# A change to a kernel

A Trainium2 kernel in Tile. Each change is traced through the code before it is run; then its result is given, and at the end why.

## The inputs

From the reference program:

~~~python
D_MODEL = 1024
BATCH = 1
SEQ = 256
DEPTH = 1
N_HEADS = 8
QK_NOPE_DIM = 64
QK_ROPE_DIM = 32
V_HEAD_DIM = 64
Q_LORA_RANK = 384
KV_LORA_RANK = 256
ROPE_BASE = 10000.0
Q_BLOCK = 128
QK_DIM = QK_NOPE_DIM + QK_ROPE_DIM
ATTN_WIDTH = N_HEADS * V_HEAD_DIM
CONV_CHANNELS = 512
CONV_KERNEL = 31
N_GROUPS = 4
EXPERTS_PER_GROUP = 8
TOP_K_IN_GROUP = 2
D_EXPERT = 128
EPS = 1e-6
SPLIT_POINTS = tuple(int(v) for v in np.cumsum([Q_LORA_RANK, KV_LORA_RANK, QK_ROPE_DIM, 2 * CONV_CHANNELS]))
IN_COLS = Q_LORA_RANK + KV_LORA_RANK + QK_ROPE_DIM + 2 * CONV_CHANNELS + 2 * D_MODEL
DEPTH_2 = 2
CHUNK = 64
N_MIXERS = 2
GDN_QK_HEADS = 8
GDN_V_HEADS = 16
GDN_HEAD_DIM = 128
GDN_QK_WIDTH = GDN_QK_HEADS * GDN_HEAD_DIM
GDN_V_WIDTH = GDN_V_HEADS * GDN_HEAD_DIM
GDN_CONV_CH = 2 * GDN_QK_WIDTH + GDN_V_WIDTH
GDN_IN_WIDTH = GDN_CONV_CH + GDN_V_WIDTH + 2 * GDN_V_HEADS
CONV_WIDTH = 4
FOX_HEADS = 16
FOX_HEAD_DIM = 64
FOX_WIDTH = FOX_HEADS * FOX_HEAD_DIM
def setup_inputs(seed=0):
    out = dict(first_inputs(seed))
    for name, value in second_inputs(seed + 1).items():
        if name != "x":
            out[name + "_2"] = value
    return out
def setup_inputs(seed=0):
    import zlib
    import numpy as np
    out = dict(_drawn_inputs(seed))
    spreads = {}
    factors = {'ada_b': 3.096,
     'norm1_g': 8.0,
     'norm2_g': 5.966,
     'q_norm_g': 8.0,
     'kv_norm_g': 8.0,
     'conv_b': 8.0,
     'conv_ln_g': 8.0,
     'conv_ln_b': 8.0,
     'router_group_b': 8.0,
     'router_expert_b': 8.0,
     'final_norm_g': 2.706,
     'ada_b_2': 3.192,
     'a_norm_w_2': 3.118,
     'b_qn_w_2': 8.0,
     'b_kn_w_2': 8.0,
     'b_f_bias_2': 27.64}
    for name, (base, spread) in spreads.items():
        noise = np.random.default_rng([zlib.crc32(name.encode()), seed]).standard_normal(out[name].shape)
        drawn = base * np.exp(spread * noise) if base else spread * noise
        out[name] = __import__('jax').numpy.asarray(drawn.astype(out[name].dtype))
    for name, factor in factors.items():
        out[name] = (out[name] * factor).astype(out[name].dtype)
    return out
~~~

## The kernel

This version passes the check below. Parts that the changes do not touch are left out, as marked.

~~~python
import math
from contextlib import ExitStack
from types import SimpleNamespace
import numpy as np
import concourse.bacc as bacc
import concourse.bass as bass
import concourse.tile as tile
from concourse import mybir
from concourse.bass_utils import run_bass_kernel_spmd
F = mybir.dt.float32
R = mybir.dt.float32r
B16 = mybir.dt.bfloat16
# ... lines 13 to 25 left out
    def __init__(self, load, body, split=True):
        self.load, self.body, self.split = load, body, split
# ... lines 28 to 110 left out
        while self.q and (j is None or j in self.q):
# ... lines 112 to 116 left out
class Kern:
    def __init__(self, tc, ctx, inp, out, taps=None):
        self.tc, self.nc, self.ctx, self.inp, self.out, self.taps = tc, tc.nc, ctx, inp, out, taps
        self.const = ctx.enter_context(tc.tile_pool(name="const", bufs=1))
        self.wp = ctx.enter_context(tc.tile_pool(name="weights", bufs=1))
        self.sm = ctx.enter_context(tc.tile_pool(name="small", bufs=2))
# ... lines 123 to 125 left out
        self.NR, self.NH = 4, 4
        self.feed = Feed()
    def tap(self, name, ap, rearr=None):
        if self.taps is None or name not in self.taps:
# ... lines 130 to 139 left out
    def constants(self):
        nc, c = self.nc, self.const
        jp = c.tile([128, 128], F, name="jp")
        nc.gpsimd.iota(jp, pattern=[[1, 128]], base=0, channel_multiplier=-1,
# ... lines 144 to 163 left out
        nc.gpsimd.iota(pid, pattern=[[0, 1]], base=0, channel_multiplier=1)
# ... lines 165 to 174 left out
    def vec_load(self, rows_list):
        nc = self.nc
        n = sum(r.shape[0] for r in rows_list)
        raw = self.sm.tile([n, 128], F, name="vecraw", bufs=2)
        o = 0
        for r in rows_list:
            nc.sync.dma_start(raw[o:o + r.shape[0], :], r)
            o += r.shape[0]
        return raw
    def vec_turn(self, raw, name):
        nc = self.nc
        n = raw.shape[0]
        p = self.ptp()
        nc.tensor.transpose(p[:, :n], raw, self.ident[:n, :n])
# ... lines 189 to 191 left out
    def wdma(self, w2d, k0, kn, n0, n):
        raw = self.wp.tile([128, 2048], F, name="raw", bufs=self.NR)
        v = raw[:, :kn * n].rearrange("p (k n) -> p k n", k=kn)
# ... lines 195 to 197 left out
    def split(self, src, pool, name, shape, **kw):
        nc = self.nc
        hi = pool.tile(shape, R, name=name + "_hi", **kw)
        lo = pool.tile(shape, R, name=name + "_lo", **kw)
# ... lines 202 to 204 left out
    def wpieces(self, w2d, ka, kb, n0, n, hl=None):
# ... lines 206 to 216 left out
        def hi(pc, v, ks, i):
            if i == 0:
                kn = pc[1]
                pair = hl() if hl else [self.wp.tile([128, 2048], R, name="hl", bufs=self.NH) for _ in range(2)]
# ... lines 221 to 234 left out
    def gemm_tok_g(self, h, ko, w2d, n0, n, evac, psum=None):
# ... lines 236 to 239 left out
        def body():
            nc, pieces = self.nc, st["pc"]
            hh, hl = h
# ... lines 243 to 250 left out
            for t, (k0, kn, whi, wlo) in order:
                for k in range(kn):
                    kk = k0 + k
                    a = hh[:, kk, t * 128:(t + 1) * 128]
                    b = hl[:, kk, t * 128:(t + 1) * 128]
# ... lines 256 to 270 left out
    def gemm_wide(self, h, ko, w2d, n0, evac, n=256, step=8):
        pts = []
        def make(ka, kb):
# ... lines 274 to 277 left out
            def body():
# ... lines 279 to 281 left out
                hh, hl = h
                (k0, kn, whi, wlo), = st["pc"]
                cost = 0.0
                for t in range(2):
                    for k in range(kn):
                        kk = k0 + k
                        a = hh[:, kk, t * 128:(t + 1) * 128]
                        b = hl[:, kk, t * 128:(t + 1) * 128]
# ... lines 290 to 301 left out
    def gemm_tok_m(self, h, ko, w2d, n0, n, evac, i0):
# ... lines 303 to 306 left out
        def body():
            (_, _, whi, wlo), = st["pc"]
            hh, hl = h
            for i in range(n // 256):
                p = self.pmm().rearrange("p (t n) -> p t n", t=2)
                sl = slice(256 * i, 256 * i + 256)
                for t in range(2):
                    for k in range(ko):
                        a, b = [o[:, k, t * 128:(t + 1) * 128] for o in (hh, hl)]
# ... lines 316 to 322 left out
    def gemm_parts(self, h, ko, w2d, n0, evac, parts, hl=None):
        st, pts = {}, {}
        def make(i, ts, ka, kb):
            def load():
                if i:
                    return []
                st["pc"], todo = self.wpieces(w2d, 0, ko, n0, 256, hl)
# ... lines 330 to 347 left out
    def gemm_feat_g(self, h, ko, w2d, n0, n, evac):
# ... lines 349 to 352 left out
        def body():
            nc, pieces = self.nc, st["pc"]
            hh, hl = h
            cost = 0.0
            for bp in range(n // 256):
                p = self.pmm().rearrange("p (b t) -> p b t", b=2)
                for b in range(2):
                    c0 = bp * 256 + b * 128
                    for k0, kn, whi, wlo in pieces:
                        for k in range(kn):
                            kk = k0 + k
                            wa, wb = whi[:, k, c0:c0 + 128], wlo[:, k, c0:c0 + 128]
                            nc.tensor.matmul(p[:, b, :], wa, hh[:, kk, :], start=kk == 0, stop=False)
                            nc.tensor.matmul(p[:, b, :], wa, hl[:, kk, :], start=False, stop=False)
# ... lines 367 to 385 left out
    def ada_load(self, w2d, ci, early=False, tiles=None):
        wv = w2d.rearrange("(p j) n -> p j n", j=8)
        out = []
        for hf in range(2):
            if tiles:
                raw = tiles[hf]
            elif early and hf:
                raw = self.wp.tile([128, 2048], F, name="rawh", tag="hl", bufs=self.NH)
            else:
                raw = self.wp.tile([128, 2048], F, name="raw", bufs=self.NR)
            v = raw.rearrange("p (j n) -> p j n", j=4)
# ... lines 397 to 421 left out
        return Job(load, body, split=False)
# ... lines 423 to 507 left out
    def to_feat(self, xn, ko, pool, name, a, b=None, keep=False, tags=None, **kw):
        def kws(i):
            return dict(tag=tags[i], bufs=1) if tags else kw
        hi = pool.tile([128, ko, 256], R, name=name + "_hi", **kws(0))
        lo = pool.tile([128, ko, 256], R, name=name + "_lo", **kws(1))
# ... lines 513 to 569 left out
    def rope_tables(self, keep, pos):
# ... lines 571 to 574 left out
        for nm, src, n in (("c", pc, 2), ("r", prow, 256)):
            if n == 2:
                hi_i, lo_i = [pool.tile([128, 2], I32, name=f"p{i}") for i in "hl"]
                hi_f, lo_f = [pool.tile([128, 2], F, name=f"pf{i}") for i in "hl"]
# ... lines 579 to 648 left out
    def block1a(self):
        nc, tc, inp, feed = self.nc, self.tc, self.inp, self.feed
        const = self.const
        with tc.tile_pool(name="p1", bufs=1) as pool, tc.manual_schedule(engines=MANUAL):
# ... lines 653 to 665 left out
            h = (U("h_hi", "H0", 8, 256, dt=R), U("h_lo", "H1", 8, 256, dt=R))
# ... lines 667 to 728 left out
    def block1_rest(self, pool, U, x, h, crep, ql, kvl, qss, kss, gq, gk, vraw, craw):
# ... lines 730 to 767 left out
        def latent_done(dst):
# ... lines 769 to 771 left out
            t_ = [U(f"{nm}T_{i}", tags[1 + i], ko, 256, dt=R) for i in range(2)]
# ... lines 773 to 797 left out
        for n, c0 in (("b2s", 3072), ("sc2s", 4096)):
            nc.sync.dma_start(bst[n], inp["ada_b"][0, c0:c0 + 1024].rearrange("(p j) -> p j", j=8))
        def rope(dst, src, nh):
            c, s = [a[:, :, None, :].to_broadcast([128, 2, nh, 16]) for a in (self.cos, self.sin)]
            x1, x2 = src[:, :, :, 0:16], src[:, :, :, 16:32]
            t_ = [pool.tile([128, 2, 8, 16], F, name="rp", bufs=4)[:, :, :nh] for _ in range(4)]
            for t, a, b, eng in zip(t_, (x1, x2, x2, x1), (c, s, c, s), (nc.vector, nc.vector, nc.gpsimd, nc.gpsimd)):
# ... lines 805 to 843 left out
        ah = U("ah", "T1", 4, 256, dt=R)
        al = U("al", "T2", 4, 256, dt=R)
# ... lines 846 to 865 left out
        yh = U("yh", "H0", 8, 256, dt=R)
        yl = U("yl", "H1", 8, 256, dt=R)
        uh = U("u_hi", "T4", 4, 256, dt=R)
        ul = U("u_lo", "T5", 4, 256, dt=R)
# ... lines 870 to 928 left out
        def silu(b):
            nc.scalar.activation(cv[:, b, :], cv[:, b, :], AF.Silu, scale=lng[:, b:b + 1], bias=lnb[:, b:b + 1])
        def parts():
            for b in range(4):
                nc.scalar.activation(uh[:, b, :], cv[:, b, :], AF.Copy)
                nc.vector.tensor_sub(ul[:, b, :], cv[:, b, :], uh[:, b, :].bitcast(F))
        feed.later(lambda: [silu(b) for b in range(4)], 1.2)
        feed.later(parts, 2.4)
        feed.chain((0.0, lambda: rowd.append(self.row_put(cols["gt1"]))), (6.0, lambda: self.row_get(rowd[0], gt1)))
        feed.finish(two[1])
        feed.drain()
        feed.finish()
        self.tap("x1", x)
    def attend(self, pool, n, kd, qk_of, turned, mask, full, scale, v_of, group, step, need=None):
        nc, ident = self.nc, self.ident
        st = [{} for _ in range(n)]
        rs = pool.tile([128, n // 4, 2, 4], F, name="rsum")
        nks = [128 * full, 256]
        pairs = [(kt, t) for kt in range(2) for t in range(2) if 128 * kt < nks[t]]
        def turn(hd):
            if need:
                need(hd)
            qk = pool.tile([kd, 2, 256], F, name="qkT", bufs=3)
            p = self.ptp()[:kd, :].rearrange("p (a t) -> p a t", a=2)
            for t in range(2):
                for a, src in enumerate(qk_of(t, hd)):
                    nc.tensor.transpose(p[:, a, t * 128:(t + 1) * 128], src, ident)
            turned(hd, qk, p)
            st[hd]["qk"] = qk
        def score(hd):
            qk = st[hd]["qk"]
            s = self.ptp().rearrange("p (t k) -> p t k", t=2)
            for t in range(2):
                m, c0 = mask(t)
                nc.tensor.matmul(s[:, t, :nks[t]], qk[:, 0, t * 128:(t + 1) * 128], qk[:, 1, :nks[t]],
                                 start=True, stop=False)
                nc.tensor.matmul(s[:, t, c0:c0 + m.shape[-1]], self.identb, m, start=False, stop=True)
            nb = self.sm.tile([128, 2], F, name="snb", bufs=6)
            P = st[hd]["P"] = pool.tile([128, 2, 256], F, name="P", bufs=3)
            if nks[0] == 256:
                nc.vector.reduce_max(nb, s, axis=AX.X)
            else:
                for t in range(2):
                    nc.vector.reduce_max(nb[:, t:t + 1], s[:, t, :nks[t]], axis=AX.X)
            nc.vector.tensor_scalar(nb, nb, -scale, None, op0=OP.mult)
            for t in range(2):
                nc.scalar.activation(P[:, t, :nks[t]], s[:, t, :nks[t]], AF.Exp, scale=scale, bias=nb[:, t:t + 1],
                                     accum_out=rs[:, hd // 4, t, hd % 4:hd % 4 + 1])
        def pturn(hd):
            P = st[hd]["P"]
            pt = self.ptp().rearrange("p (k q) -> p k q", k=2)
            for kt, t in pairs:
                nc.tensor.transpose(pt[:, kt, t * 128:(t + 1) * 128], P[:, t, kt * 128:(kt + 1) * 128], ident)
            PT = pool.tile([128, 2, 256], F, name="PT", bufs=2)
            if full == 2:
                nc.scalar.activation(PT, pt, AF.Copy)
            else:
                nc.scalar.activation(PT[:, 0, :], pt[:, 0, :], AF.Copy)
                nc.vector.tensor_copy(PT[:, 1, 128:], pt[:, 1, 128:])
            st[hd]["PT"] = PT
        def weigh(hd):
            i, j = hd // 4, hd % 4
            if j == 0:
                st[hd]["po"] = self.ptp().rearrange("p (t h d) -> p t h d", t=2, h=4)
            po, PT = st[4 * i]["po"], st[hd]["PT"]
            for t in range(2):
                kts = range(nks[t] // 128)
                for kt in kts:
                    nc.tensor.matmul(po[:, t, j], PT[:, kt, t * 128:(t + 1) * 128], v_of(kt, hd),
                                     start=kt == 0, stop=kt == kts[-1])
            if j == 3:
                group(i, po, rs[:, i])
        self.staged(n, (turn, score, pturn, weigh), step)
    def staged(self, n, stages, us):
        m = len(stages)
        for r in range(n + m - 1):
            for j in range(m):
# ... lines 1006 to 1011 stand in the diff
        nc = self.nc
        M = 32 * nt
        pg = self.ptp()[:, :256]
        for k in range(8):
            for s in range(nt):
                nc.tensor.matmul(pg[32 * s:32 * s + 32, :], xs[:, k, c0 + 32 * s:c0 + 32 * s + 32],
                                 gu[s][:, :, k * 128:(k + 1) * 128], start=k == 0, stop=k == 7)
        sg = pool.tile([128, 128], F, name="esg", bufs=2)
        nc.scalar.activation(sg[:M], pg[:M, 0:128], AF.Silu)
        hid = pool.tile([128, 128], F, name="ehid", bufs=2)
        nc.vector.scalar_tensor_tensor(hid[:M], pg[:M, 128:256], wslot[:M], sg[:M], op0=OP.mult, op1=OP.mult)
        return hid
    def ffn2(self, pool, nt, hid, dn):
        nc = self.nc
        M = 32 * nt
        pt = self.ptp()
        nc.tensor.transpose(pt[:, :M], hid[:M, :], self.ident[:M, :M])
        hT = pool.tile([128, 128], F, name="ehT", bufs=2)
        nc.vector.tensor_copy(hT[:, :M], pt[:, :M])
        out = []
        for n in range(2):
            py = self.pmm()
            sl = slice(n * 512, (n + 1) * 512)
            for s in range(nt):
                nc.tensor.matmul(py[32 * s:32 * s + 32, :], hT[:, 32 * s:32 * s + 32], dn[s][:, sl],
                                 start=True, stop=True)
            ys = pool.tile([128, 512], F, name="eys", bufs=1)
            yh = pool.tile([128, 512], R, name="eyh", bufs=2)
            yl = pool.tile([128, 512], R, name="eyl", bufs=2)
            nc.vector.tensor_mul(ys[:M], py[:M], self.gt2[:M, sl])
            nc.scalar.activation(yh[:M], ys[:M], AF.Copy)
            nc.vector.tensor_sub(yl[:M], ys[:M], yh[:M].bitcast(F))
            out.append((yh, yl))
        return out
    def ffn3(self, nt, ys, acc, first, last, PT):
        nc = self.nc
        M = 32 * nt
        for n in range(2):
            yh, yl = ys[n]
            for t in range(2):
                w = PT[:M, t * 128:(t + 1) * 128]
                nc.tensor.matmul(acc[t][n], w, yh[:M], start=first, stop=False)
                nc.tensor.matmul(acc[t][n], w, yl[:M], start=False, stop=last)
    def one_hots(self, pool, iota, c0, n, slot, wk, x=""):
        nc = self.nc
        w, bufs = (n, 1) if x else (256, 2)
        pw = pool.tile([128, 2, w], F, name="pw" + x, bufs=bufs)[:, :, :n]
        pf = pool.tile([128, 2, w], R, name="pf" + x, bufs=bufs)[:, :, :n]
        tmp = pool.tile([128, 2, 256], F, name="pwt", bufs=1)[:, :, :n]
        rel = pool.tile([128, 2, 2], F, name="relslot", bufs=2)
        for i in range(2):
            nc.vector.tensor_scalar(rel[:, i, :], slot[i], -float(c0), None, op0=OP.add)
        for t in range(2):
            nc.vector.tensor_scalar(pw[:, t, :], iota[:, :n], rel[:, 0, t:t + 1], wk[0][:, t:t + 1],
                                    op0=OP.is_equal, op1=OP.mult)
            nc.gpsimd.tensor_scalar(tmp[:, t, :], iota[:, :n], rel[:, 1, t:t + 1], wk[1][:, t:t + 1],
                                    op0=OP.is_equal, op1=OP.mult)
            nc.vector.tensor_add(pw[:, t, :], pw[:, t, :], tmp[:, t, :])
            nc.vector.tensor_scalar(pf[:, t, :], pw[:, t, :], 0.0, None, op0=OP.is_gt)
        return pw, pf
    def slot_side(self, pool, pw, c0, m, PT, wslot):
        nc = self.nc
        p = self.ptp()[:, :256]
        for t in range(2):
            nc.tensor.transpose(p[:m, t * 128:(t + 1) * 128], pw[:, t, c0:c0 + m], self.ident)
        jk = pool.tile([128, 256], B16, name="ptj", bufs=2)
        nc.scalar.activation(jk[:m], p[:m], AF.Copy, accum_out=wslot[:m])
        nc.vector.tensor_scalar(PT[:m], p[:m], 0.0, None, op0=OP.is_gt)
    def gather(self, xh, pf, c0, n, xs):
        nc = self.nc
        for j in range(8):
            p = self.ptp()[:, :n]
            i = 0
            for t in range(2):
                for src in xh:
                    nc.tensor.matmul(p, src[:, t, j::8], pf[:, t, c0:c0 + n], start=i == 0, stop=i == 3)
                    i += 1
            nc.scalar.activation(xs[:, j, :n], p, AF.Identity, scale=self.a2s[:, j:j + 1],
                                 bias=self.b2s[:, j:j + 1])
    def dyn_index(self, pool, j, tag):
        nc = self.nc
        ind = pool.tile([128, 32], F, name="dind" + tag)
        nc.vector.tensor_scalar(ind, self.obase, float(j), None, op0=OP.is_le)
        i2 = pool.tile([128, 32], F, name="dind2" + tag)
        nc.vector.scalar_tensor_tensor(i2, self.oend, float(j), ind, op0=OP.is_gt, op1=OP.mult)
        r = pool.tile([128, 2], F, name="dr" + tag)
        nc.vector.tensor_mul(ind, i2, self.eio)
        nc.vector.reduce_sum(r[:, 0:1], ind, axis=AX.X)
        nc.vector.reduce_sum(r[:, 1:2], i2, axis=AX.X)
        nc.vector.tensor_scalar(r[:, 0:1], r[:, 0:1], 128.0, self.pidf, op0=OP.mult, op1=OP.add)
        nc.vector.tensor_scalar(r[:, 1:2], r[:, 1:2], -65536.0, 65536.0, op0=OP.mult, op1=OP.add)
# ... lines 1103 to 1111 stand in the diff
        uv = inp["expert_w_up"].rearrange("l g e (p j) f -> (l g e p) (j f)", j=8)
        dv = inp["expert_w_down"].rearrange("l g e f d -> (l g e f) d")
        for j, idx in enumerate(idxs):
            for dst, src in ((gu[j][:, 0, :], gv), (gu[j][:, 1, :], uv), (dd[:, j, :], dv)):
# ... lines 1116 to 1122 stand in the diff
        nc.sync.dma_start(self.g2s, inp["norm2_g"][0].rearrange("(p j) -> p j", j=8))
        self.rw = c.tile([128, 8, 36], F, name="rw")
        nc.sync.dma_start(self.rw[:, :, 0:32], inp["router_expert_w"][0].rearrange("(k p) n -> p k n", p=128))
        nc.sync.dma_start(self.rw[:, :, 32:36], inp["router_group_w"][0].rearrange("(k p) n -> p k n", p=128))
        self.rb = c.tile([128, 36], F, name="rb")
        nc.sync.dma_start(self.rb[:, 0:32], bcast(inp["router_expert_b"][0], 128))
        nc.sync.dma_start(self.rb[:, 32:36], bcast(inp["router_group_b"][0], 128))
    def moe(self, x):
        nc, tc, inp, feed = self.nc, self.tc, self.inp, self.feed
# ... lines 1132 to 1148 stand in the diff
                e = etile()
                if s < 4:
                    nc.sync.dma_start(e[:, 0, :], gate[4 * q + s])
                    nc.sync.dma_start(e[:, 1, :], up[4 * q + s])
                else:
                    s2 = 4 * q + 2 * (s - 4)
                    nc.sync.dma_start(e, down[s2:s2 + 2].rearrange("e f d -> f e d"))
                loaded[i] = e
            def quad(q):
                for i in range(6 * q, 6 * q + 6):
                    if i not in loaded:
                        eload(i)
# ... lines 1161 to 1170 stand in the diff
            self.eio = iota[:, 0:32]
            es = T("es", 32)
            nc.vector.tensor_scalar(es, self.eio, 32.0, None, op0=OP.mult)
            rev = T("rev", 8)
            nc.vector.tensor_scalar(rev, iota[:, 0:8], -1.0, 8.0, op0=OP.mult, op1=OP.add)
            m2 = self.mod2
            a2 = T("a2", 8)
            self.a2s = T("a2s", 8)
            b2, self.b2s = m2["b2"], m2["b2s"]
            nc.vector.scalar_tensor_tensor(a2, m2["sc2"], 1.0, self.g2, op0=OP.add, op1=OP.mult)
            nc.vector.scalar_tensor_tensor(self.a2s, m2["sc2s"], 1.0, self.g2s, op0=OP.add, op1=OP.mult)
            with tc.manual_schedule(engines={ET.PE}):
                r = self.rstd_parts(self.ssq4, 1024)
                xn = self.scaled(x, r, pool.tile([128, 2, 1024], F, name="xn2", tag="xs", bufs=2))
                h2 = pool.tile([128, 8, 256], F, name="h2", tag="xs", bufs=2)
                lg = T("lg", 2, 36)
                for k0 in range(0, 8, 2):
                    p = self.feat_t(xn, k0)
                    for k in range(2):
                        kk = k0 + k
                        if k == 0:
                            nc.scalar.activation(h2[:, kk, :], p[:, k, :], AF.Identity, scale=a2[:, kk:kk + 1],
                                                 bias=b2[:, kk:kk + 1])
                        else:
                            nc.vector.tensor_scalar(h2[:, kk, :], p[:, k, :], a2[:, kk:kk + 1], b2[:, kk:kk + 1],
                                                    op0=OP.mult, op1=OP.add)
                self.row_get(self.row_put(m2["gt2"]), self.gt2)
                for t in range(2):
                    p = self.ptp()[:, :36]
                    for k in range(8):
                        nc.tensor.matmul(p, h2[:, k, t * 128:(t + 1) * 128], self.rw[:, k, :],
                                         start=k == 0, stop=k == 7)
                    nc.vector.tensor_add(lg[:, t, :], p, self.rb)
                self.tap("lg", lg)
                nc.scalar.activation(xh[0], xn, AF.Copy)
                def first_max(src, m, n, name):
                    eq = T(name + "q", 2, n)
                    nc.vector.tensor_tensor(eq, src, m[:, :, None].to_broadcast([128, 2, n]), OP.is_equal)
                    rv = rev[:, None, 0:n].to_broadcast([128, 2, n])
                    nc.vector.tensor_mul(eq, eq, rv)
                    mr = T(name + "r", 2)
                    nc.vector.reduce_max(mr, eq, axis=AX.X)
                    oh = T(name, 2, n)
                    nc.vector.tensor_tensor(oh, rv, mr[:, :, None].to_broadcast([128, 2, n]), OP.is_equal)
                    return oh
                gl = lg[:, :, 32:36]
                gm = T("gm", 2)
                nc.vector.reduce_max(gm, gl, axis=AX.X)
                ge = T("ge", 2, 4)
                nc.vector.tensor_tensor(ge, gl, gm[:, :, None].to_broadcast([128, 2, 4]), OP.subtract)
                nc.scalar.activation(ge, ge, AF.Exp)
                gs = T("gs", 2)
                ohg = first_max(gl, gm, 4, "ohg")
                lm = T("lm", 2, 4, 8)
                ev4 = lg[:, :, 0:32].rearrange("p t (g e) -> p t g e", g=4)
                es_ = T("esel", 2, 8)
                for t in range(2):
                    nc.vector.tensor_tensor(lm[:, t], ev4[:, t], ohg[:, t, :, None].to_broadcast([128, 4, 8]),
                                            OP.mult)
                    nc.vector.reduce_sum(es_[:, t], lm[:, t].rearrange("p g e -> p e g"), axis=AX.X)
                m1 = T("m1", 2)
                nc.vector.reduce_max(m1, es_, axis=AX.X)
                oh1 = first_max(es_, m1, 8, "oh1")
                e2 = T("e2", 2, 8)
                nc.vector.scalar_tensor_tensor(e2, oh1, NEG, es_, op0=OP.mult, op1=OP.add)
                mx2 = T("mx2", 2)
                nc.vector.reduce_max(mx2, e2, axis=AX.X)
                dd = T("dd", 2)
                nc.vector.tensor_sub(dd, mx2, m1)
                nc.scalar.activation(dd, dd, AF.Exp)
                oh2 = first_max(e2, mx2, 8, "oh2")
                o32 = [T(f"o32{i}", 2, 4, 8) for i in range(2)]
                for t in range(2):
                    for i, oh in enumerate((oh1, oh2)):
                        nc.vector.tensor_tensor(o32[i][:, t], ohg[:, t, :, None].to_broadcast([128, 4, 8]),
                                                oh[:, t, None, :].to_broadcast([128, 4, 8]), OP.mult)
                of = [o.rearrange("p t g e -> p t (g e)") for o in o32]
                mm = T("mm2", 2, 32, dt=B16)
                nc.vector.tensor_add(mm, of[0], of[1])
                nc.vector.reduce_sum(gs, ge, axis=AX.X)
                den = T("den", 2)
                nc.vector.scalar_tensor_tensor(den, dd, 1.0, gs, op0=OP.add, op1=OP.mult)
                w1 = T("w1", 2)
                nc.vector.reciprocal(w1, den)
                w2 = T("w2", 2)
                nc.vector.tensor_mul(w2, w1, dd)
                wk = [w1, w2]
                pr = self.ptp()
                rk = pr[:, 0:64].rearrange("p (t e) -> p t e", t=2)
                cnt_ = pr[:, 64:96]
                nc.tensor.matmul(cnt_, self.onesb, mm[:, 0], start=True, stop=False)
                nc.tensor.matmul(cnt_, self.onesb, mm[:, 1], start=False, stop=True)
                nc.tensor.matmul(rk[:, 0], self.tribf, mm[:, 0], start=True, stop=True)
                nc.tensor.matmul(rk[:, 1], self.onesb, mm[:, 0], start=True, stop=False)
                nc.tensor.matmul(rk[:, 1], self.tribf, mm[:, 1], start=False, stop=True)
                ci = T("ci", 32, dt=I32)
                nc.vector.tensor_scalar(ci, cnt_, 31.0, None, op0=OP.add)
                nc.vector.tensor_scalar(ci, ci, 5, None, op0=OP.arith_shift_right)
                nov = T("nov", 32)
                nc.vector.tensor_copy(nov, ci)
                nc.vector.tensor_scalar(nov, nov, -1.0, 0.0, op0=OP.add, op1=OP.max)
                cs = [T("csa", 32), T("csb", 32)]
                nc.vector.tensor_copy(cs[0], nov)
                for i, sh_ in enumerate((1, 2, 4, 8, 16)):
                    a, b = cs[i % 2], cs[1 - i % 2]
                    nc.vector.tensor_add(b[:, sh_:], a[:, sh_:], a[:, :32 - sh_])
                    nc.vector.tensor_copy(b[:, :sh_], a[:, :sh_])
                self.oend = cs[1]
                self.obase = T("obase", 32)
                nc.vector.tensor_sub(self.obase, self.oend, nov)
                tot = T("tot", 1, dt=I32)
                nc.vector.tensor_copy(tot, self.oend[:, 31:32])
                diff = T("diff", 32)
                nc.vector.tensor_scalar(diff, self.obase, 32.0, 992.0, op0=OP.mult, op1=OP.add)
                nc.vector.tensor_sub(diff, diff, es)
                slot_e = T("slote", 2, 32)
                for t in range(2):
                    nc.vector.scalar_tensor_tensor(slot_e[:, t], rk[:, t], 32.0, diff, op0=OP.is_ge, op1=OP.mult)
                    nc.vector.tensor_add(slot_e[:, t], slot_e[:, t], rk[:, t])
                    nc.vector.tensor_add(slot_e[:, t], slot_e[:, t], es)
                slots = []
                for i in range(2):
                    pr_ = T(f"sp{i}", 2, 32)
                    nc.vector.tensor_mul(pr_, of[i], slot_e)
                    s_ = T(f"sk{i}", 2)
                    nc.vector.reduce_sum(s_, pr_, axis=AX.X)
                    slots.append(s_)
                nc.vector.tensor_sub(xh[1], xn, xh[0].bitcast(F))
                hot = {0: self.one_hots(pool, iota, 0, 256, slots, wk)}
                didx = [self.dyn_index(pool, j, f"d{j}") for j in range(2)]
                feed.finish()
# ... lines 1302 to 1320 stand in the diff
                        nc.vector.tensor_add(x[:, t, sl], acc2[t][n], x[:, t, sl])
            with tc.manual_schedule(engines={ET.PE}):
                acc = [[self.pmm(), self.ptp()] for _ in range(2)]
                wslot = T("wslot", 9)
                order = [0, 1, 2, 3, 4, 5, 8, 6, 7]
                st = {q: {} for q in order}
                xs = {}
                def prep(i):
# ... lines 1329 to 1335 stand in the diff
                        n = 256 if q < 8 else 64
                        c0 = 128 * q
                        if q:
                            hot[q] = self.one_hots(pool, iota, c0, n, slots, wk)
                        xs[q // 2] = pool.tile([128, 8, 256], F, name="xs", bufs=2)
                        self.gather(xh, hot[q][1], 0, n, xs[q // 2])
                    m = 128 if q < 8 else 64
                    s["PT"] = pool.tile([128, 256], R, name="PTs", bufs=4)
                    self.slot_side(pool, hot[q - q % 2][0], 128 * (q % 2), m, s["PT"], wslot[:, q:q + 1])
                def s1(i):
                    q = order[i]
                    s = st[q]
                    s["nt"] = 4 if q < 8 else 2
                    s["hid"] = self.ffn1(pool, s["nt"], xs[q // 2], 128 * (q % 2), s["w"][0], wslot[:, q:q + 1])
                def s2(i):
                    s = st[order[i]]
                    s["y"] = self.ffn2(pool, s["nt"], s["hid"], s["w"][1])
                def s3(i):
                    q = order[i]
                    s = st[q]
                    self.ffn3(s["nt"], s["y"], acc, i == 0, i == 8, s["PT"])
                self.staged(9, (prep, s1, s2, s3), 0)
        return acc
    def join(self, U, acc, x, mid=None):
        nc = self.nc
        gf = U("gfin", "M0", 1024)
        nc.sync.dma_start(gf, bcast(self.inp["final_norm_g"], 128))
        ss = self.sm.tile([128, 2, 2, 2], F, name="jss", bufs=1)
        xg = U("xg", "P0", 2, 1024)
        junk = U("jjunk", "M1", 2, 1024, dt=B16)
        order = [(t, n) for n in range(2) for t in range(2)]
        for t, n in order:
            sl = slice(512 * n, 512 * n + 512)
            nc.vector.tensor_add(x[:, t, sl], acc[t][n], x[:, t, sl])
            eng = nc.gpsimd if n == 0 else nc.vector
            eng.tensor_tensor(xg[:, t, sl], x[:, t, sl], gf[:, sl], OP.mult)
            nc.scalar.activation(junk[:, 0, sl], x[:, t, sl], AF.Square, accum_out=ss[:, 0, t, n:n + 1])
        if mid:
            mid()
        for t, n in order:
            sl = slice(512 * n, 512 * n + 512)
            nc.scalar.activation(junk[:, 1, sl], xg[:, t, sl], AF.Square, accum_out=ss[:, 1, t, n:n + 1])
        if mid:
            mid()
        sq = self.sm.tile([128, 2, 2], F, name="jsq", bufs=1)
        nc.vector.tensor_add(sq, ss[:, :, :, 0], ss[:, :, :, 1])
        r1 = self.rstd(sq[:, 0, :], 1.0 / 1024, 2)
        if mid:
            mid()
        r12 = self.sm.tile([128, 2], F, name="jr", bufs=1)
        nc.gpsimd.tensor_tensor(r12, r1, r1, OP.mult)
        nc.gpsimd.tensor_tensor(r12, r12, sq[:, 1, :], OP.mult)
        r2 = self.rstd(r12, 1.0 / 1024, 2)
        nc.gpsimd.tensor_tensor(r2, r2, r1, OP.mult)
        xn = self.scaled(xg, r2, U("xn", "P1", 2, 1024))
        def resid():
            for t in range(2):
                nc.vector.tensor_scalar(x[:, t, :], xg[:, t, :], r1[:, t:t + 1], None, op0=OP.mult)
        self.feed.later(resid, 3.0)
        return xn
    def softplus_g(self, x, t):
        nc = self.nc
        nc.vector.scalar_tensor_tensor(t[0], x, -1.0, x, op0=OP.mult, op1=OP.max)
        nc.scalar.activation(t[1], t[0], AF.Exp, scale=-1.0)
        nc.vector.tensor_scalar(t[3], x, 0.0, None, op0=OP.max)
        yield
        nc.vector.tensor_scalar(t[0], t[1], 2.0, None, op0=OP.add)
        yield
        nc.vector.reciprocal(t[2], t[0])
        yield
        nc.vector.tensor_mul(t[0], t[1], t[2])
        yield
        nc.vector.tensor_mul(t[1], t[0], t[0])
        yield
        nc.vector.tensor_scalar(t[2], t[1], 1.0 / 17, None, op0=OP.mult)
        yield
        for d in (15, 13, 11, 9, 7, 5, 3):
            nc.vector.scalar_tensor_tensor(t[2], t[2], 1.0 / d, t[1], op0=OP.add, op1=OP.mult)
# ... lines 1414 to 1418 left out
    def ada2(self, i, j, tiles=None):
# ... lines 1420 to 1436 left out
    def block2_setup(self):
# ... lines 1438 to 1452 left out
        raw = self.vec_load([inp["a_conv_w_2"][0].rearrange("t (b c) -> (t b) c", c=128)])
        def turn():
            self.aconv = self.vec_turn(raw, "aconv")
            nc.vector.tensor_scalar(self.qw[0:64], self.qw[0:64], kw[0:64], 0.125, op0=OP.mult, op1=OP.mult)
        self.feed.later(turn, 20.0)
    def layer_a(self, acc, x):
        tc = self.tc
        with tc.tile_pool(name="p3", bufs=1, reuse_waits="tile") as pool, \
                tc.tile_pool(name="p3d", bufs=1, space=bass.MemoryType.DRAM) as dram, \
# ... lines 1462 to 1464 left out
    def gdn(self, pool, dram, acc, x):
# ... lines 1466 to 1468 left out
        def T(name, *shape):
            return pool.tile([128] + list(shape), F, name=name)
# ... lines 1471 to 1539 left out
        h = (U("h3_hi", "H0", 8, 256, dt=R), U("h3_lo", "H1", 8, 256, dt=R))
# ... lines 1541 to 1702 left out
        XT = [U("XT0", "X1", 2048), self.wp.tile([128, 2048], F, name="XT1", tag="raw", bufs=self.NR)]
# ... lines 1704 to 1750 left out
        def x2(g_):
# ... lines 1752 to 1769 left out
        for f in (place, x1, u1, x2, u2):
# ... lines 1771 to 1774 left out
        wk = U("wk", "X1", 4, 4, 128)
        W0, Wd, St, o1 = [wk[:, i] for i in range(4)]
# ... lines 1777 to 1781 left out
        def gated(hg):
# ... lines 1783 to 1798 left out
            ohl = U(f"o{hg}", ("M0", "M1", "A0", "P0")[hg], 2, 4, 256, dt=R)
# ... lines 1800 to 1814 left out
        def delta(hg, step):
# ... lines 1816 to 1832 left out
            pw = four(lambda j: (Uf[g_][:, 0, h0 + j, :], v[:, 0, j, :]))
            nc.vector.tensor_tensor(Wd, pw, bc(dk[:, 0]), OP.mult)
            nc.scalar.activation(W0, pw, AF.Copy)
# ... lines 1836 to 1850 left out
            pw = four(lambda j: (Uf[g_][:, 1, h0 + j, :], R2[:, j, :]))
            nc.scalar.activation(W1, pw, AF.Copy)
# ... lines 1853 to 1938 left out
    def layer_b(self, x):
        tc = self.tc
        with tc.tile_pool(name="p4", bufs=1, reuse_waits="tile") as pool, \
                tc.manual_schedule(engines=MANUAL):
            self.fox(pool, x)
    def fox(self, pool, x):
        nc, inp, feed, ident, fx = self.nc, self.inp, self.feed, self.ident, self.fx
        def T(name, *shape, dt=F):
            return pool.tile([128] + list(shape), dt, name=name)
        fx.pool, fx.done = pool, set()
        h = [pool.tile([128, 8, 256], R, name="h4" + n, tag="h" + n, bufs=1) for n in "hl"]
# ... lines 1950 to 1953 left out
        oh, ol = T("oh4", 8, 256, dt=R), T("ol4", 8, 256, dt=R)
# ... lines 1955 to 1985 left out
        of = pool.tile([128, 4, 2, 256], F, name="of", tag="X", bufs=1)
# ... lines 1987 to 2021 left out
        def proj(i, parts, hl=None):
# ... lines 2023 to 2032 left out
            return self.gemm_parts((oh, ol), 8, inp["b_w_out_2"][0], 256 * i, ev, parts, hl)
# ... lines 2034 to 2045 left out
        jc, jd = [proj(i, [((0,), 0, 8), ((1,), 0, 8)],
                       lambda t=t: [pool.tile([128, 2048], R, name=n + "w", tag=n, bufs=1) for n in t])
                  for i, t in ((2, ("hh", "hl")), (3, ("qa", "ka")))]
# ... lines 2049 to 2066 left out
        self.tiles = tiles
# ... lines 2068 to 2070 left out
def build(tc, inp, out, taps=None, stop=None):
    with ExitStack() as ctx:
# ... lines 2073 to 2077 left out
        if stop == "1":
            with tc.tile_pool(name="pj", bufs=1) as pool:
# ... lines 2080 to 2099 left out
~~~

## The check

Each version is built for the chip and then run in the instruction-level simulator with its race detector on. The run must end, and the outputs must be finite and agree with the reference within bounds. A version can fail by a data race, a semaphore race, a deadlock, NaN or inf, wrong values, a read of memory that it has not written, or a refusal by the build. The simulator fills memory that was never written with NaN and refuses most reads of bytes that still belong to an earlier tile. Tile gives a tile its slot at its first write; tiles of one tag take their slots in the order in which the code first writes them, while other ready work may be reordered; a deadlock over slots is found when the kernel is built.

## Change 1, to the kernel above

~~~diff
--- before.py
+++ after.py
@@ -1006,6 +1006,7 @@
                 if 0 <= r - j < n:
                     stages[j](r - j)
                     self.feed.run(us)
+    ECYC = ["ex0", "ex1", "ex2", "ex3", "ex4", "raw", "raw", "raw", "hl", "hl", "hl", "hl", "raw"]
     ATT2_STEP, ORDER = 1.3, "a1b2c3"
     CONV_RATE, ATT1_STEP, LEAD = 1.7, 1.6, 800
     def ffn1(self, pool, nt, xs, c0, gu, wslot):
@@ -1103,9 +1104,8 @@
         idx = pool.tile([128, 1], I32, name="didx" + tag)
         nc.vector.tensor_add(idx, r[:, 0:1], r[:, 1:2])
         return idx
-    def dyn_load(self, idxs, tile):
+    def dyn_load(self, idxs, gu, dd):
         nc, inp = self.nc, self.inp
-        gu, dd = [tile(), tile()], tile()
         for d in gu + [dd]:
             nc.gpsimd.memset(d, 0.0)
         gv = inp["expert_w_gate"].rearrange("l g e (p j) f -> (l g e p) (j f)", j=8)
@@ -1116,7 +1116,7 @@
                 nc.gpsimd.indirect_dma_start(out=dst, out_offset=None, in_=src,
                                              in_offset=bass.IndirectOffsetOnAxis(ap=idx[:, 0:1], axis=0),
                                              bounds_check=32 * 128 - 1, oob_is_err=False)
-        return gu, [dd[:, 0, :], dd[:, 1, :]]
+        return gu, [dd[:, j, :] for j in range(len(idxs))]
     def moe_consts(self):
         nc, inp, c = self.nc, self.inp, self.const
         self.g2s = c.tile([128, 8], F, name="g2s")
@@ -1132,17 +1132,15 @@
         with tc.tile_pool(name="p2", bufs=1, reuse_waits="tile") as pool:
             def T(name, *shape, dt=F):
                 return pool.tile([128] + list(shape), dt, name=name)
-            EX = 3
             gate = inp["expert_w_gate"].rearrange("l g e (p j) f -> (l g e) p (j f)", j=8)
             up = inp["expert_w_up"].rearrange("l g e (p j) f -> (l g e) p (j f)", j=8)
             down = inp["expert_w_down"].rearrange("l g e f d -> (l g e) f d")
-            cyc = ["ex"] * EX + ["hl"] * self.NH + ["raw"] * self.NR
+            def etile():
+                tag = self.ECYC[cnt[0] % len(self.ECYC)]
+                cnt[0] += 1
+                pl, n = {"raw": (self.wp, self.NR), "hl": (self.wp, self.NH)}.get(tag, (pool, 1))
+                return pl.tile([128, 2048], F, name="ew", tag=tag, bufs=n).rearrange("p (a n) -> p a n", a=2)
             cnt = [0]
-            def etile():
-                tag = cyc[cnt[0] % len(cyc)]
-                cnt[0] += 1
-                pl, n = {"raw": (self.wp, self.NR), "hl": (self.wp, self.NH), "ex": (pool, EX)}[tag]
-                return pl.tile([128, 2048], F, name="ew", tag=tag, bufs=n).rearrange("p (a n) -> p a n", a=2)
             loaded = {}
             def eload(i):
                 q, s = divmod(i, 6)
@@ -1161,10 +1159,12 @@
                 gu = [loaded[6 * q + s] for s in range(4)]
                 dn = [loaded[6 * q + 4 + s // 2][:, s % 2, :] for s in range(4)]
                 return gu, dn
-            xh = [T(f"x2{i}", 2, 1024, dt=R) for i in range(2)]
+            for i in range(2):
+                eload(i)
             self.gt2 = T("gt2r", 1024)
             iota = T("iota", 256)
-            for i in range(EX + self.NH):
+            xh = [T(f"x2{i}", 2, 1024, dt=R) for i in range(2)]
+            for i in range(2, len(self.ECYC)):
                 eload(i)
             nc.gpsimd.iota(iota, pattern=[[1, 256]], base=0, channel_multiplier=0,
                            allow_small_or_imprecise_dtypes=True)
@@ -1302,19 +1302,18 @@
             rv = nc.values_load(tot[0:1, 0:1], min_val=0, max_val=16)
             with tc.If(rv > 2):
                 acc2 = [[self.pmm(), self.ptp()] for _ in range(2)]
-                def xtile():
-                    return self.wp.tile([128, 2048], F, name="ew", tag="raw", bufs=self.NR) \
-                        .rearrange("p (a n) -> p a n", a=2)
-                for i in range(1, 8):
-                    pwx, pfx = self.one_hots(pool, iota, 1024 + 64 * i, 64, slots, wk, "x")
-                    gu, dn = self.dyn_load([self.dyn_index(pool, 2 * i + j, f"m{j}") for j in range(2)], xtile)
+                xdn = T("xdn", 1024)
+                for j in range(2, 16):
+                    pwx, pfx = self.one_hots(pool, iota, 1024 + 32 * j, 32, slots, wk, "x")
+                    gux = pool.tile([128, 2048], F, name="gux", tag="xs", bufs=2).rearrange("p (a n) -> p a n", a=2)
+                    self.dyn_load([self.dyn_index(pool, j, "m")], [gux], xdn[:, None, :])
                     wsx = pool.tile([128, 1], F, name="wsx", bufs=1)
                     PTx = pool.tile([128, 256], R, name="PTs", bufs=4)
-                    self.slot_side(pool, pwx, 0, 64, PTx, wsx)
+                    self.slot_side(pool, pwx, 0, 32, PTx, wsx)
                     xsx = pool.tile([128, 8, 256], F, name="xsx", tag="xs", bufs=2)
-                    self.gather(xh, pfx, 0, 64, xsx)
-                    ys = self.ffn2(pool, 2, self.ffn1(pool, 2, xsx, 0, gu, wsx), dn)
-                    self.ffn3(2, ys, acc2, i == 1, i == 7, PTx)
+                    self.gather(xh, pfx, 0, 32, xsx)
+                    ys = self.ffn2(pool, 1, self.ffn1(pool, 1, xsx, 0, [gux], wsx), [xdn])
+                    self.ffn3(1, ys, acc2, j == 2, j == 15, PTx)
                 for t in range(2):
                     for n in range(2):
                         sl = slice(512 * n, 512 * n + 512)
@@ -1329,7 +1328,8 @@
                     q = order[i]
                     s = st[q]
                     if q == 8:
-                        s["w"] = self.dyn_load(didx, etile)
+                        gu, dn = [etile(), etile()], etile()
+                        s["w"] = self.dyn_load(didx, gu, dn)
                     else:
                         s["w"] = quad(q)
                     if q % 2 == 0:
~~~

### Trace

1. The diff in order.
 - `ECYC` is a class list of 13 tags: `ex0` to `ex4`, three `raw`, four `hl`, one `raw`.
 - `dyn_load` takes its tiles `gu, dd` from the caller and returns `len(idxs)` down slices.
 - In `moe`, `etile` cycles over `ECYC`. The one `ex` tag with 3 slots becomes five tags with 1 slot each in `p2`.
 - Loads 0 and 1 are written first, `xh` moves below `iota`, and the preload grows from 7 tiles to 13.
 - The overflow `If` goes from 7 trips of 64 slots to 14 trips of 32. Gate and up go in `gux` (tag `xs`), down in the new `xdn`. The `raw` tag leaves that block.
 - `prep` for `q == 8` makes its three tiles before calling `dyn_load`.

2. Tag counts. `ECYC` holds 5 ex + 4 raw + 4 hl = 13, and NR = NH = 4, so each cycle uses every slot of each tag once. Call c therefore needs at most that call c-13 and the earlier calls of its tag are released. For `raw`, calls 5, 6, 7, 12 are followed by 18, 19, 20, 25. The fixed expert loads number 48 and the dynamic ones 3, so calls run from 0 to 50.

3. Does a later load wait on a tile whose reader stands behind it on TensorE?
 - The preload makes calls 0 to 12, which is quads 0 and 1 and load 12 of quad 2. No reuse yet.
 - `prep(2)` makes calls 13 to 17. They need calls 0 to 4, quad 0. Gate and up 0 to 3 are read by `ffn1` in round 1. Call 4, a down tile, is read by `ffn2` of quad 0 in round 2, after `prep(2)` in the code.
 - The waiting instruction is a `nc.sync.dma_start`. The PE work of `prep(2)` is gather and slot_side, which read `xh`, `hot` and `ident`, not the new tile. The next PE work is `ffn1` of quad 1 (calls 6 to 11, already loaded) and `ffn2` of quad 0. These proceed and release call 4. No cycle.

4. A middle trip and the last.
 - `order` puts 8 at index 6. Quad 5 ends at call 35, so the dynamic tiles are calls 36, 37, 38, with remainders 10, 11, 12: hl, hl, raw. They need calls of their tags released at most up to 23, 24 and 25, which are quad 3's second down tile and two tiles of quad 4. Quad 3's `ffn2` and quad 4's `ffn1` are both in round 5, before `prep(6)`.
 - Quad 6 takes 39 to 44, needing 26 to 31: quad 4's remaining tiles and quad 5's first two. Quad 4's `ffn2` is in round 6, quad 5's `ffn1` likewise, and `prep(7)` is in round 7.
 - Quad 7 takes 45 to 50, needing 32 to 37. Calls 34 and 35 are quad 5's down tiles, read in round 7; 36 and 37 are the dynamic gate/up tiles, read by `ffn1` in round 7. `prep(8)` is in round 8. Closed.

5. Does holding all four `raw` slots from the preload starve anything before quad 0 runs?
 - The former overflow block took `raw` through `xtile`, and it stands before the staged experts. That would have been a deadlock with the new preload, but the diff removes it: `gux` is tag `xs`, `xdn` is its own tile, and none of the printed `If` body asks for `raw` or `hl`.
 - `feed.finish()` also stands before the experts. A pending job loading `raw` there would wait on slots freed only later on manual PE order. `block1_rest` ends with `feed.drain()` and `feed.finish()`, and no printed line of `moe` adds a job. The printed `block2_setup` part adds only `turn`, which uses `vecraw` and PSUM. What the left-out lines of `build` and `block2_setup` queue cannot be read. No printed line makes the cycle.

6. `xs` in the overflow loop has 2 slots. Before it, `xn` and `h2` hold them; `h2` ends with the `lg` matmuls and `xn` with `tensor_sub(xh[1], ...)`, both before the `If`.
 - Trip j = 2: the memset of `gux` takes one slot, the gather into `xsx` the other. Both are last read by that trip's `ffn1`.
 - Trip 3 takes them again in the same order; trip 15 likewise. Afterwards `prep(0)` takes the tag. No tile needs a third slot.

7. `xdn` is one tile rewritten 14 times. Each trip's memset and indirect DMA follow the previous `ffn2` reads through tile access tracking. `xdn[:, None, :]` is [128, 1, 1024] and `dd[:, 0, :]` is written for the only index. `dn = [xdn]` gives `dn[0][:, sl]` as [128, 512], legal for the matmul. GpSimd memsets SBUF only, and the dynamic DMA stays on GpSimd, which the Trainium skill's DMA page gives as the issuer for indirect transfers.

8. Does 32 cover the same slots? Slots past rank 32 are `1024 + 32*obase + rank - 32`. The old trips 1 to 7 covered blocks 2 to 15; new j = 2 to 15 covers the same, with c0 from 1088 to 1504. `didx` covers blocks 0 and 1 through q = 8.
 - With nt = 1, M = 32: `slot_side` writes `PT[:32]` and `wsx[:32]`; the gather writes `xsx[:, j, :32]`; `ffn1` reads columns 0 to 31 and writes `pg[0:32]`; `hid[:32]` is transposed into `hT[:, :32]`; `py[0:32]` follows; `ffn3` contracts 32 partitions. Nothing unwritten is read.
 - `acc2` starts at j == 2 and stops at j == 15, each group in its own PSUM tile, so no other `first_mm` clears its bits, as the PSUM page of the Trainium skill requires.

9. The name `m` for `dyn_index` gives one slot for each scratch tile where two tags stood. Each index is read by its three DMAs before the next trip's tile is needed. `pwx` and `pfx` are 32 wide and read by the same trip only.

10. Moved writes. `xh[0]` is first written by the activation after `lg`, still after its `T` call. `iota` and `self.gt2` keep their writers. `cnt` is set before the first `etile` call.

11. Space: two more 8 KiB ex tiles and 4 KiB for `xdn`, less small scratch, near 20 KiB per partition. The printed `p2` and weight tiles come to roughly 180 KiB against about 208 usable on the SBUF page; the constants are left out, so the total cannot be formed.

12. Weighing. The riskiest new access is the early hold on all `raw` slots; the overflow block's move to `xs` and `xdn` closes the visible conflict. Left over are unseen feed jobs and the unseen constant total. The arithmetic and slot order hold, so a pass is forecast, with deadlock or lack of space as the remaining dangers.

Verdict before the run: it passes the check (chance of passing: 73 in 100).

### Result

The version passed the check.

## Why change 1 passed

A near version deadlocked:

~~~text
DeadlockException: Deadlock detected!
Tile pw_3026 (needed by I-3020, BassTileConditionalBlock from kernel.py::1302) is waiting for a slot of tag 'pw' (without tag= or offset=, a tile's tag is its name) of pool 'p2' (bufs=2); only 1 of that tag's slots is held (by pw_2967), but this control-flow block can't start until as many are free as its body uses.
Tile ew_5041 (needed by I-5042, InstDMACopy from kernel.py::1148) is waiting for a slot of tag 'ex0' of pool 'p2' (bufs=1); all of that tag's slots are held by ew_2746.
Tile ew_5044 (needed by I-5045, InstDMACopy from kernel.py::1148) is waiting for a slot of tag 'ex1' of pool 'p2' (bufs=1); all of that tag's slots are held by ew_2749.
[cut]
~~~

From that version to this one:

~~~diff
--- before.py
+++ after.py
@@ -1054,8 +1054,9 @@
                 nc.tensor.matmul(acc[t][n], w, yh[:M], start=first, stop=False)
                 nc.tensor.matmul(acc[t][n], w, yl[:M], start=False, stop=last)
-    def one_hots(self, pool, iota, c0, n, slot, wk):
-        nc = self.nc
-        pw = pool.tile([128, 2, 256], F, name="pw", bufs=2)[:, :, :n]
-        pf = pool.tile([128, 2, 256], R, name="pf", bufs=2)[:, :, :n]
+    def one_hots(self, pool, iota, c0, n, slot, wk, x=""):
+        nc = self.nc
+        w, bufs = (n, 1) if x else (256, 2)
+        pw = pool.tile([128, 2, w], F, name="pw" + x, bufs=bufs)[:, :, :n]
+        pf = pool.tile([128, 2, w], R, name="pf" + x, bufs=bufs)[:, :, :n]
         tmp = pool.tile([128, 2, 256], F, name="pwt", bufs=1)[:, :, :n]
         rel = pool.tile([128, 2, 2], F, name="relslot", bufs=2)
@@ -1304,5 +1305,5 @@
                 xdn = T("xdn", 1024)
                 for j in range(2, 16):
-                    pwx, pfx = self.one_hots(pool, iota, 1024 + 32 * j, 32, slots, wk)
+                    pwx, pfx = self.one_hots(pool, iota, 1024 + 32 * j, 32, slots, wk, "x")
                     gux = pool.tile([128, 2048], F, name="gux", tag="xs", bufs=2).rearrange("p (a n) -> p a n", a=2)
                     self.dyn_load([self.dyn_index(pool, j, "m")], [gux], xdn[:, None, :])
~~~

The riskiest place is a pool tag held across `tc.If(rv > 2)`. The message states the rule: a control-flow block "can't start until as many are free as its body uses".

`hot = {0: self.one_hots(pool, iota, 0, 256, slots, wk)}` fills one `pw` slot before the block. `prep(0)` and `prep(1)` read it afterwards, through `hot[q - q % 2][0]`.

In the near version the block's `one_hots` call also used tag `pw`, `bufs=2`. Its 14 trips wanted both slots while `pw_2967` (likely `hot[0]`) held one, and that tile's last readers stood behind the block. The `ex0` and `ex1` waits are likely consequences: `ew_2746` and `ew_2749` would be freed by expert work that follows the block.

Here the call passes `"x"`, so `name="pw" + x` makes a separate tag `pwx` with `bufs=1`, and likewise `pfx`. No tile outside the block holds them. The kernel before the change already passed `"x"`; the change rewrites that call for 32 slots and keeps it.

The same rule applies to `raw`. The preload now holds all four `raw` slots before the block, and the removal of `xtile` leaves the printed body asking for none. The block's `xs` tiles find both slots releasable, since `xn` and `h2` have their last reads before it. Keeping `xtile` with this preload was not run.

On a chip. No chip run of this version is shown, and a pass in the simulator leaves that open.

The trace in hindsight. The forecast was right. Step 5 came nearest the deciding rule: it saw that preloaded `raw` tiles would block the overflow body and that `xtile` is gone. Step 6 closed `xs`. Step 9 says `pwx` and `pfx` are "read by the same trip only", which is true, but it never asks whether `hot[0]` holds `pw` across the block, so the separate tag's purpose goes unnamed. The recounted call numbers, quads, rounds and slot ranges (36 to 38, 45 to 50, 1088 to 1504) agree with the code. Steps 5 and 11 leaned on left-out lines, for queued feed jobs and for the constants; the pass settles both for the build.

To carry over. When a change edits the body of a Tile `If` or what is preloaded before it, list each tag the body uses and check that no tile still to be read after the block holds one of the slots the body needs.
